# A change to a kernel

A Trainium2 kernel in Tile. Each change is traced through the code before it is run; then its result is given, and at the end why.

## The inputs

From the reference program:

~~~python
D_MODEL = 1024
BATCH = 1
SEQ = 512
DEPTH = 1
GRID_W = 64
CTX_LEN = 256
D_MIX = D_MODEL
D_POOL = D_MIX // 2
POOL_WINDOWS = (2, 4, 8, 16)
POOL_GW = D_POOL // len(POOL_WINDOWS)
D_ATTN = D_MIX - D_POOL
NA_HEADS = 8
NA_HEAD_DIM = D_ATTN // NA_HEADS
NA_KH_MAX = 8
NA_KW = 16
D_IN = D_POOL + 3 * D_ATTN
PEER_HEADS = 8
PEER_NKEYS = 128
PEER_N_EXPERTS = PEER_NKEYS * PEER_NKEYS
PEER_TOPK = 16
PEER_DKEY = 256
PEER_TOKEN_BLOCK = 128
N_MOD = 6
EPS = 1e-6
kernel_name = 'hybrid_pool_natten_peer_dit_layer'
_drawn_inputs = setup_inputs
def setup_inputs(seed: int = 0) -> dict:
    key = jax.random.key(seed)
    ks = jax.random.split(key, 18)
    f32 = jnp.float32
    D = D_MODEL
    def nrm(k, shape, s):
        return jax.random.normal(k, shape, f32) * s
    return {
        'x': nrm(ks[0], (BATCH, SEQ, D), 1.0),
        'c': nrm(ks[1], (BATCH, D), 1.0),
        'ctx': nrm(ks[2], (BATCH, CTX_LEN, D), 1.0),
        'c_ctx': nrm(ks[3], (D,), 1.0),
        'ada_w': nrm(ks[4], (DEPTH, D, N_MOD * D), 0.5 * D ** -0.5),
        'ada_b': nrm(ks[5], (DEPTH, N_MOD * D), 0.01),
        'norm1_g': 1.0 + nrm(ks[6], (DEPTH, D), 0.05),
        'w_in': nrm(ks[7], (DEPTH, D, D_IN), D ** -0.5),
        'pool_w': nrm(ks[8], (DEPTH, len(POOL_WINDOWS), POOL_GW, POOL_GW), POOL_GW ** -0.5),
        'pool_scale': 1.0 + nrm(ks[9], (DEPTH, D_POOL), 0.1),
        'na_rpb': nrm(ks[10], (DEPTH, NA_HEADS, 2 * NA_KH_MAX - 1, 2 * NA_KW - 1), 0.2),
        'w_out': nrm(ks[11], (DEPTH, D_MIX, D), D_MIX ** -0.5),
        'norm2_g': 1.0 + nrm(ks[12], (DEPTH, D), 0.05),
        'peer_wq': nrm(ks[13], (DEPTH, D, PEER_HEADS * PEER_DKEY), D ** -0.5),
        'peer_keys': nrm(ks[14], (DEPTH, PEER_HEADS, 2, PEER_NKEYS, PEER_DKEY // 2), (PEER_DKEY // 2) ** -0.5),
        'peer_u': nrm(ks[15], (DEPTH, PEER_N_EXPERTS, D), D ** -0.5),
        'peer_v': nrm(ks[16], (DEPTH, PEER_N_EXPERTS, D), 0.5),
        'final_g': 1.0 + nrm(ks[17], (D,), 0.05),
    }
def setup_inputs(seed=0):
    import zlib
    import numpy as np
    out = dict(_drawn_inputs(seed))
    spreads = {}
    factors = {'ctx': 2.667, 'ada_b': 4.277, 'norm1_g': 4.156, 'na_rpb': 8.0, 'norm2_g': 2.827}
    for name, (base, spread) in spreads.items():
        noise = np.random.default_rng([zlib.crc32(name.encode()), seed]).standard_normal(out[name].shape)
        drawn = base * np.exp(spread * noise) if base else spread * noise
        out[name] = jnp.asarray(drawn.astype(out[name].dtype))
    for name, factor in factors.items():
        out[name] = (out[name] * factor).astype(out[name].dtype)
    return out
~~~

## The kernel

This version passes the check below.

~~~python
from contextlib import ExitStack
import concourse.bass as bass
import concourse.tile as tile
from concourse import mybir
F32 = mybir.dt.float32
F32R = mybir.dt.float32r
BF = mybir.dt.bfloat16
F16 = mybir.dt.float16
I32 = mybir.dt.int32
U32 = mybir.dt.uint32
AF = mybir.ActivationFunctionType
OP = mybir.AluOpType
AX = mybir.AxisListType
P = 128
D = 1024
KC = D // P
SEQ = 512
CTX = 256
H = 8
NK = 128
TOPK = 16
EPS = 1e-6
NEG = -1e30
TD = 384
NAHEAD = 48
AH0 = 28
TW = 32
NTB = TD // TW
TB = 16
GSCALE = 32768.0
WCH = 4
SIZES = [16 // (a + 1) for a in range(16)]
STARTS = [sum(SIZES[:a]) for a in range(16)]
NCAND = sum(SIZES)
WINDOWS = (2, 4, 8, 16)
def build(tc, A, out, taps=None):
    nc = tc.nc
    es = ExitStack()
    with es:
        _build(tc, nc, es, A, out, taps or {})
def _build(tc, nc, es, A, out, taps):
    PS = bass.MemoryType.PSUM
    persist = es.enter_context(tc.tile_pool(name="persist", bufs=1))
    stream = es.enter_context(tc.tile_pool(name="stream", bufs=1))
    dram = es.enter_context(tc.tile_pool(name="dram", bufs=1, space=bass.MemoryType.DRAM))
    ps1 = es.enter_context(tc.tile_pool(name="ps1", bufs=2, space=PS))
    def tap(name, ap):
        if name in taps:
            nc.sync.dma_start(taps[name], ap)
    act = nc.scalar.activation
    def mm3(o, lh, ll, rh, rl, start, stop):
        nc.tensor.matmul(o, lh, rh, start=start, stop=False)
        nc.tensor.matmul(o, lh, rl, start=False, stop=False)
        nc.tensor.matmul(o, ll, rh, start=False, stop=stop)
    def split(x, hi, lo):
        act(hi, x, AF.Copy)
        nc.vector.tensor_sub(lo, x, hi.bitcast(F32))
    dma_engines = [nc.sync]
    def load_raw(src, eng=None):
        t = stream.tile([P, KC, 256], F32, tag="raw", name="raw", bufs=3)
        (eng or nc.sync).dma_start(t, src)
        return t
    def load_split(src):
        t = load_raw(src)
        hi = stream.tile([P, KC, 256], F32R, tag="whi", name="whi", bufs=2)
        lo = stream.tile([P, KC, 256], F32R, tag="wlo", name="wlo", bufs=2)
        split(t, hi, lo)
        return hi, lo
    identf = persist.tile([P, P], F32, name="identf")
    nc.sync.dma_start(identf, A["ident"])
    small = persist.tile([P, 68], F32, name="small")
    nc.sync.dma_start(small, A["small"])
    g1T, g2T, psc, adab = small[:, 0:8], small[:, 8:16], small[:, 16:20], small[:, 20:68]
    edge = persist.tile([P, 64], F32, name="edge")
    nc.sync.dma_start(edge, A["edge"])
    mhalf = persist.tile([P, 8], F32, name="mhalf")
    nc.vector.memset(mhalf, -0.5)
    xq = [persist.tile([P, D], F32, name=f"xq{t}") for t in range(4)]
    modT = persist.tile([P, 48, 2], F32, name="modT")
    front = ExitStack()
    fp = front.enter_context(tc.tile_pool(name="front", bufs=1))
    psf = front.enter_context(tc.tile_pool(name="psf", bufs=2, space=PS))
    ccr = fp.tile([P, 16], F32, name="ccr")
    nc.sync.dma_start(ccr, A["cc"])
    cc = persist.tile([P, KC, 2], F32, name="cc")
    ccf = cc.rearrange("p k c -> p (k c)")
    et = fp.tile([P, 16], F32, name="et")
    act(et, ccr, AF.Exp, scale=-1.0)
    nc.vector.tensor_scalar_add(et, et, 1.0)
    nc.vector.reciprocal(et, et)
    nc.vector.tensor_mul(ccf, ccr, et)
    ones = persist.tile([P, P], F32, name="ones")
    nc.vector.memset(ones, 1.0)
    def load_ada(c, kp):
        t = stream.tile([P, 2, D], F32, tag="raw", name="awr", bufs=3)
        nc.sync.dma_start(t, A["ada"][c, kp])
        return t
    def ada_pe(c):
        pts = [ps1.tile([P, 512], F32, tag="p1", name="pada") for _ in range(2)]
        for kp in range(4):
            w = load_ada(c, kp)
            for j in range(2):
                k = 2 * kp + j
                for n in range(2):
                    nc.tensor.matmul(pts[n][0:2, :], cc[:, k, :], w[:, j, n * 512:(n + 1) * 512],
                                     start=k == 0, stop=k == KC - 1)
        rows = [fp.tile([2, 512], F32, tag="pr", name="arow", bufs=3) for _ in range(2)]
        for n in range(2):
            act(rows[n], pts[n][0:2, :], AF.Copy)
        pt = psf.tile([P, 512], F32, tag="O", name="pada2")
        for k in range(KC):
            nc.tensor.transpose(pt[:, 2 * k:2 * k + 2], rows[k // 4][:, (k % 4) * P:(k % 4 + 1) * P], identf[0:2, 0:2])
        nc.vector.tensor_add(modT[:, 8 * c:8 * c + 8, :], pt[:, 0:16].rearrange("p (a c) -> p a c", c=2),
                             adab[:, 8 * c:8 * c + 8][:, :, None].to_broadcast([P, 8, 2]))
    def ada_dve(c, pool, tag, bufs):
        acc = pool.tile([P, D], F32, tag=tag, name="aacc", bufs=bufs)
        for kp in range(4):
            w = load_ada(c, kp)
            for j in range(2):
                k = 2 * kp + j
                if k == 0:
                    nc.vector.tensor_scalar(acc, w[:, j, :], cc[:, k, 0:1], None, op0=OP.mult)
                else:
                    nc.vector.scalar_tensor_tensor(acc, w[:, j, :], cc[:, k, 0:1], acc, op0=OP.mult, op1=OP.add)
        return acc
    def ada_col(c, acc):
        pt = ps1.tile([P, 512], F32, tag="p1", name="pcol")
        for k in range(KC):
            nc.tensor.matmul(pt[:, k:k + 1], acc[:, k * P:(k + 1) * P], ones[:, 0:1], start=True, stop=True)
        nc.vector.tensor_add(modT[:, 8 * c:8 * c + 8, 0], pt[:, 0:8], adab[:, 8 * c:8 * c + 8])
    def ada_row(c, acc, row, pool):
        for n in range(2):
            b = pool.tile([1, 512], F32, tag="pr" if pool is fp else "cand", name="brow", bufs=3 if pool is fp else 1)
            hs = slice(n * 512, (n + 1) * 512)
            nc.scalar.dma_start(b, A["ada_b"][c:c + 1, hs])
            nc.vector.tensor_add(acc[0:1, hs], acc[0:1, hs], b)
            pt = ps1.tile([P, 512], F32, tag="p1", name="prow")
            nc.tensor.matmul(pt, ones, acc[:, n * 512:(n + 1) * 512], start=True, stop=True)
            act(row[:, n * 512:(n + 1) * 512], pt, AF.Copy)
    ada_pe(0)
    ada_pe(1)
    for t in range(4):
        nc.scalar.dma_start(xq[t], A["x"][t * P:(t + 1) * P, :])
    cxt = []
    for t in range(2):
        c_ = fp.tile([P, D], F32, tag="cx", name="cx", bufs=2)
        nc.scalar.dma_start(c_, A["ctx"][t * P:(t + 1) * P, :])
        cxt.append(c_)
    am1 = fp.tile([P, KC, 2], F32, name="am1")
    nc.vector.tensor_scalar_add(am1, modT[:, 8:16, :], 1.0)
    nc.vector.tensor_mul(am1, am1, g1T[:, :, None].to_broadcast([P, KC, 2]))
    def rstd_of(x, pool):
        st = pool.tile([P, 2], F32, tag="st", name="st", bufs=4)
        scr = pool.tile([P, D], BF, tag="pool", name="sq", bufs=3)
        act(scr, x, AF.Square, accum_out=st[:, 0:1])
        nc.vector.tensor_scalar(st[:, 1:2], st[:, 0:1], 1.0 / D, EPS, op0=OP.mult, op1=OP.add)
        nc.gpsimd.tensor_tensor(st[:, 0:1], st[:, 1:2], mhalf[:, 0:1], op=OP.pow)
        return st[:, 0:1]
    def norm_T(tiles, a_of, b_of, hi, lo, runs, pool, pst, keep=None):
        n = len(tiles)
        dg = pool.tile([P, 4, P], F32, tag="pr", name="dg", bufs=3)
        for t, x in enumerate(tiles):
            r = rstd_of(x, pool)
            nc.vector.tensor_scalar(dg[:, t, :], identf, r, None, op0=OP.mult)
        for k in range(KC):
            pt = pst.tile([P, 512], F32, tag="T", name="pT")
            for t in range(n):
                nc.tensor.matmul(pt[:, t * P:(t + 1) * P], tiles[t][:, k * P:(k + 1) * P], dg[:, t, :],
                                 start=True, stop=True)
            tmp = pool.tile([P, 512], F32, tag="pr", name="htmp", bufs=3)
            for dst, src in runs:
                act(dst(tmp), src(pt), AF.Identity, bias=b_of(k), scale=a_of(k))
            w = n * P
            nc.vector.tensor_copy(hi[:, k, :w], tmp[:, :w])
            nc.vector.tensor_sub(lo[:, k, :w], tmp[:, :w], hi[:, k, :w].bitcast(F32))
            if keep is not None:
                keep(k, tmp)
    chi = fp.tile([P, KC, CTX], F32R, tag="m8", name="chi", bufs=2)
    clo = fp.tile([P, KC, CTX], F32R, tag="m8", name="clo", bufs=2)
    norm_T(cxt, lambda k: am1[:, k, 1:2], lambda k: modT[:, k, 1:2], chi, clo,
           [(lambda t: t[:, :CTX], lambda p: p[:, :CTX])], fp, psf)
    hhi = persist.tile([P, KC, SEQ], F32R, tag="hhi", name="hhi")
    hlo = persist.tile([P, KC, SEQ], F32R, tag="hlo", name="hlo")
    def edges(t):
        return t.rearrange("p (a c) -> p a c", c=64)[:, ::7, :]
    norm_T(xq, lambda k: am1[:, k, 0:1], lambda k: modT[:, k, 0:1], hhi, hlo,
           [(lambda t: t[:, 64:448], lambda p: p[:, 0:384]),
            (edges, lambda p: p[:, 384:512].rearrange("p (a c) -> p a c", c=64))], fp, psf)
    VN = [fp.tile([P, 512], F32, name=f"vn{t}") for t in range(6)]
    KT = [fp.tile([P, SEQ + CTX], F32, name=f"kT{j}") for j in range(4)]
    QZ = [fp.tile([P, 2, SEQ], F32, name=f"qz{j}") for j in range(4)]
    for j in range(4):
        nc.vector.memset(QZ[j][64:128, 0, :], 0.0)
        nc.vector.memset(QZ[j][0:64, 1, :], 0.0)
    xps = []
    for g in (4, 5, 6, 7, 2, 3, 0, 1):
        whi, wlo = load_split(A["w_in"][g])
        sec, half = divmod(g, 2)
        if sec == 3:
            for t in range(6):
                pt = psf.tile([P, 512], F32, tag="S", name="pz")
                sh, sl = (hhi, hlo) if t < 4 else (chi, clo)
                c0 = (t if t < 4 else t - 4) * P
                for k in range(KC):
                    mm3(pt[:, :256], sh[:, k, c0:c0 + P], sl[:, k, c0:c0 + P], whi[:, k, :], wlo[:, k, :],
                        k == 0, k == KC - 1)
                act(VN[t][:, half * 256:half * 256 + 256], pt[:, :256], AF.Copy)
            continue
        for j in range(2):
            jj = half * 2 + j
            cs = slice(j * P, (j + 1) * P)
            pt = psf.tile([P, 512], F32, tag="S", name="pz")
            for k in range(KC):
                mm3(pt, whi[:, k, cs], wlo[:, k, cs], hhi[:, k, :], hlo[:, k, :], k == 0, k == KC - 1)
            if sec == 2:
                act(KT[jj][:, :SEQ], pt, AF.Copy)
                pc = psf.tile([P, 512], F32, tag="O", name="pz2")
                for k in range(KC):
                    mm3(pc[:, :CTX], whi[:, k, cs], wlo[:, k, cs], chi[:, k, :], clo[:, k, :], k == 0, k == KC - 1)
                act(KT[jj][:, SEQ:], pc[:, :CTX], AF.Copy)
            elif sec == 1:
                for e in range(2):
                    r = slice(e * 64, e * 64 + 64)
                    act(QZ[jj][r, e, 0:384], pt[r, 64:448], AF.Copy, scale=0.125)
                    act(QZ[jj][r, e, 384:512].rearrange("p (a c) -> p a c", c=64), edges(pt[r, :]), AF.Copy, scale=0.125)
            else:
                xp = fp.tile([P, 528], F32, tag="xp", name="xp", bufs=4)
                nc.vector.memset(xp[:, 0:8], 0.0)
                nc.vector.memset(xp[:, 520:528], 0.0)
                act(xp[:, 8:520].rearrange("p (r c) -> p r c", c=64), pt.rearrange("p (c r) -> p r c", r=8), AF.Copy)
                xps.append(xp)
    mixh = persist.tile([P, KC, SEQ], F32R, tag="hhi", name="mixh")
    mixl = persist.tile([P, KC, SEQ], F32R, tag="hlo", name="mixl")
    def pooling(g, x):
        w = WINDOWS[g]
        pw = fp.tile([P, P], F32, tag="pw", name="pw", bufs=2)
        nc.scalar.dma_start(pw, A["pool_w"][g])
        s = fp.tile([P, 528], F32, tag="pool", name="pl", bufs=3)
        nc.vector.tensor_add(s[:, 1:528], x[:, 0:527], x[:, 1:528])
        lo_, hi_ = 1, 528
        step = 1
        while step * 2 < w:
            s2 = fp.tile([P, 528], F32, tag="pool", name="pl", bufs=3)
            a, b = lo_ + step, hi_ - step
            nc.vector.tensor_add(s2[:, a:b], s[:, a - step:b - step], s[:, a + step:b + step])
            s, lo_, hi_, step = s2, a, b, step * 2
        hw = w // 2
        nc.vector.tensor_mul(s[:, 8:8 + hw], s[:, 8:8 + hw], edge[:, g * 16:g * 16 + hw])
        nc.vector.tensor_mul(s[:, 520 - hw:520], s[:, 520 - hw:520], edge[:, g * 16 + 8:g * 16 + 8 + hw])
        po = fp.tile([P, 512], F32, tag="pool", name="po", bufs=3)
        sv = s[:, 8:520].rearrange("p (r c) -> p c r", c=64)
        xv = x[:, 8:520].rearrange("p (r c) -> p c r", c=64)
        pv = po.rearrange("p (c r) -> p c r", r=8)
        for d0, s0, n in ((0, 8, 48), (48, 0, 8), (56, 56, 8)):
            nc.vector.scalar_tensor_tensor(pv[:, d0:d0 + n, :], sv[:, s0:s0 + n, :], 1.0 / w, xv[:, s0:s0 + n, :],
                                           op0=OP.mult, op1=OP.subtract)
        pt = ps1.tile([P, 512], F32, tag="p1", name="pp")
        nc.tensor.matmul(pt, pw, po, start=True, stop=True)
        ps_ = fp.tile([P, 512], F32, tag="pool", name="psd", bufs=3)
        act(ps_, pt, AF.Copy, scale=psc[:, g:g + 1])
        nc.vector.tensor_copy(mixh[:, g, :], ps_)
        nc.vector.tensor_sub(mixl[:, g, :], ps_, mixh[:, g, :].bitcast(F32))
    for g in range(4):
        pooling(g, xps[g])
    g1row = persist.tile([P, D], F32, tag="row", name="g1row")
    ada_row(2, ada_dve(2, fp, "m8", 2), g1row, fp)
    ada_col(3, ada_dve(3, fp, "m8", 2))
    ada_col(4, ada_dve(4, fp, "m8", 2))
    a2 = persist.tile([P, KC], F32, name="a2")
    nc.vector.tensor_scalar_add(a2, modT[:, 32:40, 0], 1.0)
    nc.vector.tensor_mul(a2, a2, g2T)
    btile = []
    for i in range(2):
        b = fp.tile([P, 3, 256], F32, name=f"bt{i}")
        nc.vector.memset(b[:, 1, :], 0.0)
        btile.append(b)
    bts = {}
    def scores(h, b):
        kt, qs = KT[h // 2], QZ[h // 2][:, h % 2, b * P:(b + 1) * P]
        if b == 0:
            bts[h] = btile[h % 2]
            nc.scalar.dma_start(bts[h][:, ::2, :], A["bias"][h].rearrange("b p n -> p b n"))
        bt = bts[h]
        sp = psf.tile([P, 512], F32, tag="S", name="ps")
        if b < 3:
            nc.tensor.matmul(sp[:, 0:256], qs, kt[:, b * P:b * P + 256], start=True, stop=True)
            nc.tensor.matmul(sp[:, 256:512], qs, kt[:, SEQ:SEQ + CTX], start=True, stop=True)
            kb = [b, b + 1, 4, 5]
        else:
            nc.tensor.matmul(sp[:, 0:256], qs, kt[:, SEQ:SEQ + CTX], start=True, stop=True)
            nc.tensor.matmul(sp[:, 256:384], qs, kt[:, 0:P], start=True, stop=True)
            nc.tensor.matmul(sp[:, 384:512], qs, kt[:, 384:512], start=True, stop=True)
            kb = [4, 5, 0, 3]
        pr = fp.tile([P, 512], F32, tag="pr", name="pr", bufs=3)
        st = fp.tile([P, 4], F32, tag="ast", name="ast", bufs=6)
        bias_ap = bt[:, b // 3:b // 3 + 2, :].rearrange("p a n -> p (a n)")
        nc.vector.tensor_tensor_reduce(pr, sp, bias_ap, op0=OP.add, op1=OP.max, scale=1.0,
                                       scalar=-3.0e38, accum_out=st[:, 0:1])
        nc.vector.tensor_scalar(st[:, 1:2], st[:, 0:1], -1.0, None, op0=OP.mult)
        act(pr, pr, AF.Exp, bias=st[:, 1:2], accum_out=st[:, 2:3])
        nc.vector.reciprocal(st[:, 3:4], st[:, 2:3])
        nc.vector.tensor_scalar(pr, pr, st[:, 3:4], None, op0=OP.mult)
        return h, b, pr, kb
    def turn(h, b, pr, kb):
        tp = psf.tile([P, 512], F32, tag="T", name="tp")
        for j in range(4):
            nc.tensor.transpose(tp[:, j * P:(j + 1) * P], pr[:, j * P:(j + 1) * P], identf)
        pT = fp.tile([P, 528], F32, tag="pool", name="pT", bufs=3)[:, :512]
        nc.vector.tensor_copy(pT, tp) if b % 2 else act(pT, tp, AF.Copy)
        return h, b, pT, kb
    ops = {}
    def values(h, b, pT, kb):
        if h % 2 == 0 and b == 0:
            ops[h // 2] = psf.tile([P, 512], F32, tag="O", name="op")
        op = ops[h // 2]
        e = (h % 2) * 64
        for j in range(4):
            nc.tensor.matmul(op[e:e + 64, b * P:(b + 1) * P], VN[kb[j]][:, h * 64:(h + 1) * 64],
                             pT[:, j * P:(j + 1) * P], start=j == 0, stop=j == 3)
        if h % 2 == 1 and b == 3:
            k = 4 + h // 2
            act(mixh[:, k, :], op, AF.Copy)
            nc.vector.tensor_sub(mixl[:, k, :], op, mixh[:, k, :].bitcast(F32))
    q1, q2 = [], []
    for n in range(4 * H + 3):
        if n < 4 * H:
            q1.append(scores(n // 4, n % 4))
        if n >= 1 and q1 and (len(q1) > 2 or n >= 4 * H):
            q2.append(turn(*q1.pop(0)))
        if len(q2) > 1 or (n >= 4 * H and q2):
            values(*q2.pop(0))
    while q1:
        q2.append(turn(*q1.pop(0)))
    while q2:
        values(*q2.pop(0))
    for g in range(4):
        whi, wlo = load_split(A["w_out"][g])
        cs = slice(g * 256, (g + 1) * 256)
        for t in range(4):
            ts_ = slice(t * P, (t + 1) * P)
            pt = psf.tile([P, 512], F32, tag="S", name="po")
            for k in range(KC):
                mm3(pt[:, :256], mixh[:, k, ts_], mixl[:, k, ts_],
                    whi[:, k, :], wlo[:, k, :], k == 0, k == KC - 1)
            tmp = fp.tile([P, 512], F32, tag="pr", name="otmp", bufs=3)
            nc.vector.tensor_mul(tmp[:, :256], pt[:, :256], g1row[:, cs])
            nc.vector.tensor_add(xq[t][:, cs], xq[t][:, cs], tmp[:, :256])
    for t in range(4):
        tap(f"x1_{t}", xq[t])
    hhi = persist.tile([P, KC, SEQ], F32R, tag="hhi", name="h2hi")
    hlo = persist.tile([P, KC, SEQ], F32R, tag="hlo", name="h2lo")
    h2D = persist.tile([P, D], F32, tag="row", name="h2D")
    def keepD(k, tmp):
        pt = psf.tile([P, 512], F32, tag="O", name="pD")
        nc.tensor.transpose(pt[:, 0:P], tmp[:, 384:512], identf)
        act(h2D[:, k * P:(k + 1) * P], pt[:, 0:P], AF.Copy)
    norm_T(xq, lambda k: a2[:, k:k + 1], lambda k: modT[:, 24 + k, 0:1], hhi, hlo,
           [(lambda t: t, lambda p: p)], fp, psf, keepD)
    tap("h2D", h2D)
    front.close()
    late = es.enter_context(tc.tile_pool(name="late", bufs=1))
    ctx_manual = es.enter_context(tc.manual_schedule())
    w_dram = dram.tile([NTB, P, NK, TW], F32, name="w_dram")
    a_dram = dram.tile([NAHEAD // 2, P, 2, TD], F32, name="a_dram")
    srcs = [A["wq"][n] for n in range(8)] + [A["u4"][n] for n in range(NK // 2)]
    raws, parts = {}, {}
    def ld(n):
        if n < len(srcs):
            raws[n] = load_raw(srcs[n])
    def sp_w(n):
        if n < len(srcs):
            hi = stream.tile([P, KC, 256], F32R, tag="whi", name="whi", bufs=2)
            lo = stream.tile([P, KC, 256], F32R, tag="wlo", name="wlo", bufs=2)
            split(raws.pop(n), hi, lo)
            parts[n] = (hi, lo)
    def prod(n, half, cols):
        whi, wlo = parts[n]
        cs = slice(half * P, half * P + P)
        pt = ps1.tile([P, 512], F32, tag="p1", name="pa")
        for k in range(KC):
            mm3(pt[:, :cols], whi[:, k, cs], wlo[:, k, cs], hhi[:, k, :cols], hlo[:, k, :cols], k == 0, k == KC - 1)
        return pt
    route = ExitStack()
    kp = route.enter_context(tc.tile_pool(name="route", bufs=1))
    psk = route.enter_context(tc.tile_pool(name="psk", bufs=2, space=PS))
    rank = kp.tile([P, 32], F32, name="rank")
    nc.sync.dma_start(rank, A["rank"])
    rankb = kp.tile([P, 2, 16], F16, name="rankb")
    nc.vector.tensor_copy(rankb, rank.rearrange("p (a r) -> p a r", r=16))
    SV = [kp.tile([P, 16, 16], F32, name=f"sv{t}") for t in range(4)]
    SI = [kp.tile([P, 16, 16], U32, name=f"si{t}") for t in range(4)]
    TBS = (3, 0, 1, 2)
    score = ExitStack()
    qp = score.enter_context(tc.tile_pool(name="score", bufs=1))
    keyt, qts = {}, {}
    def wq_unit(hp):
        if hp % 2 == 0:
            keyt[hp // 2] = qp.tile([P, 2, NK], F32, tag="keys", name="keys", bufs=4)
            nc.sync.dma_start(keyt[hp // 2], A["keys"][:, hp:hp + 2, :])
        pt = prod(hp // 2, hp % 2, SEQ)
        qts[hp] = qp.tile([P, SEQ], F32, tag="qT", name="pqT", bufs=8)
        act(qts[hp], pt, AF.Copy)
    def topk_unit(q, t):
        sp = psk.tile([P, 512], F32, tag="S", name="psc")
        for j in range(4):
            hp = 4 * q + j
            nc.tensor.matmul(sp[:, j * P:(j + 1) * P], qts[hp][:, t * P:(t + 1) * P], keyt[hp // 2][:, hp % 2, :],
                             start=True, stop=True)
        sc = qp.tile([P, 4, NK], F32, tag="sc", name="sc", bufs=2)
        act(sc, sp.rearrange("p (a n) -> p a n", n=NK), AF.Copy)
        for j in range(4):
            hp = 4 * q + j
            nc.vector.max(SV[t][:, hp, 0:8], sc[:, j, :])
            nc.vector.max_index(SI[t][:, hp, 0:8], SV[t][:, hp, 0:8], sc[:, j, :])
            nc.vector.match_replace(sc[:, j, :], SV[t][:, hp, 0:8], sc[:, j, :], -3.4e38)
            nc.vector.max(SV[t][:, hp, 8:16], sc[:, j, :])
            nc.vector.max_index(SI[t][:, hp, 8:16], SV[t][:, hp, 8:16], sc[:, j, :])
    state = dict(ahead=0, pair=None)
    def ahead_unit():
        i = state["ahead"]
        if i >= NAHEAD:
            return
        state["ahead"] += 1
        n, e = divmod(i, 2)
        if e == 0:
            ld(8 + n + 3)
            sp_w(8 + n + 1)
            state["pair"] = late.tile([P, 2, TD], F32, tag="a2", name="apair", bufs=2)
        pt = prod(8 + n, e, TD)
        act(state["pair"][:, e, :], pt[:, :TD], AF.Gelu)
        if e == 1:
            nc.scalar.dma_start(a_dram[n], state["pair"])
    for n in range(3):
        ld(n)
    sp_w(0)
    for u in range(20):
        if u < 16:
            if u % 2 == 0:
                sp_w(u // 2 + 1)
                ld(u // 2 + 3)
            wq_unit(u)
        else:
            ahead_unit()
        if u >= 4:
            topk_unit((u - 4) // 4, TBS[(u - 4) % 4])
    score.close()
    wp_ = route.enter_context(tc.tile_pool(name="wbuild", bufs=1))
    iota = wp_.tile([P, NK, TB], F16, name="iota")
    nc.gpsimd.iota(iota, pattern=[[1, NK], [0, TB]], base=0, channel_multiplier=0,
                   allow_small_or_imprecise_dtypes=True)
    ED = persist.tile([P, P], I32, name="eD")
    GD = persist.tile([P, P], F32, name="gD")
    slots = {}
    def decode(t):
        sv4 = SV[t].rearrange("p (h s) k -> p h s k", s=2)
        cand = wp_.tile([P, H, NCAND], F32, tag="cand", name="cand", bufs=1)
        for a in range(8):
            n = SIZES[a]
            nc.vector.tensor_add(cand[:, :, STARTS[a]:STARTS[a] + n],
                                 sv4[:, :, 0, a:a + 1].to_broadcast([P, H, n]), sv4[:, :, 1, 0:n])
        nc.vector.tensor_add(cand[:, :, STARTS[8]:], sv4[:, :, 0, 8:16],
                             sv4[:, :, 1, 0:1].to_broadcast([P, H, 8]))
        tv = wp_.tile([P, H, 16], F32, tag="tv", name="tv", bufs=2)
        pos = wp_.tile([P, H, 16], U32, tag="pos", name="pos", bufs=2)
        for h in range(H):
            nc.vector.max(tv[:, h, 0:8], cand[:, h, :])
            nc.vector.max_index(pos[:, h, 0:8], tv[:, h, 0:8], cand[:, h, :])
            nc.vector.match_replace(cand[:, h, :], tv[:, h, 0:8], cand[:, h, :], -3.4e38)
            nc.vector.max(tv[:, h, 8:16], cand[:, h, :])
            nc.vector.max_index(pos[:, h, 8:16], tv[:, h, 8:16], cand[:, h, :])
            if h == 3:
                yield
        ge = wp_.tile([P, H, 16], F32, tag="ge", name="ge", bufs=2)
        gs = wp_.tile([P, H], F32, tag="gs", name="gs", bufs=2)
        nc.vector.tensor_sub(ge, tv, tv[:, :, 0:1].to_broadcast([P, H, 16]))
        act(ge, ge, AF.Exp)
        yield
        sib = wp_.tile([P, H, 2, 16], F16, tag="sib", name="sib", bufs=1)
        nc.vector.tensor_copy(sib.rearrange("p h s k -> p (h s) k"), SI[t])
        dsi = wp_.tile([P, H, 2, 16], F16, tag="dsi", name="dsi", bufs=1)
        nc.vector.tensor_copy(dsi[:, :, :, 0:1], sib[:, :, :, 0:1])
        nc.vector.tensor_sub(dsi[:, :, :, 1:16], sib[:, :, :, 1:16], sib[:, :, :, 0:15])
        posb = wp_.tile([P, H, 16], F16, tag="posb", name="posb", bufs=2)
        nc.vector.tensor_copy(posb, pos)
        B4 = [P, H, 16, 16]
        geb = wp_.tile(B4, F16, tag="ohi", name="geb", bufs=1)
        prd = wp_.tile(B4, F16, tag="G", name="prd", bufs=4)
        def tree(dst):
            n = 8
            while n > 1:
                nc.vector.tensor_add(prd[:, :, :, 0:n], prd[:, :, :, 0:n], prd[:, :, :, n:2 * n])
                n //= 2
            nc.vector.tensor_add(dst, prd[:, :, :, 0], prd[:, :, :, 1])
        nc.vector.tensor_tensor(geb, posb[:, :, :, None].to_broadcast(B4),
                                rankb[:, 0, None, None, :].to_broadcast(B4), op=OP.is_ge)
        nc.vector.tensor_mul(prd, geb, dsi[:, :, 0, None, :].to_broadcast(B4))
        iN = wp_.tile([P, H, 16], F32, tag="iN", name="iN", bufs=2)
        tree(iN)
        nc.vector.tensor_reduce(gs, ge, AX.X, OP.add)
        nc.vector.reciprocal(gs, gs)
        gate = GD.rearrange("p (h k) -> p h k", k=16) if t == 3 else ge
        nc.vector.tensor_mul(gate, ge, gs[:, :, None].to_broadcast([P, H, 16]))
        yield
        nc.vector.tensor_mul(prd, geb, rankb[:, 1, None, None, :].to_broadcast(B4))
        bN = wp_.tile([P, H, 16], F16, tag="bN", name="bN", bufs=2)
        tree(bN)
        nc.vector.tensor_sub(bN, posb, bN)
        yield
        nc.vector.tensor_tensor(geb, bN[:, :, :, None].to_broadcast(B4),
                                iota[:, None, None, 0:16, 0].to_broadcast(B4), op=OP.is_ge)
        nc.vector.tensor_mul(prd, geb, dsi[:, :, 1, None, :].to_broadcast(B4))
        jN = wp_.tile([P, H, 16], F32, tag="jN", name="jN", bufs=2)
        tree(jN)
        if t == 3:
            nc.vector.scalar_tensor_tensor(ED.rearrange("p (h k) -> p h k", k=16), iN, float(NK), jN,
                                           op0=OP.mult, op1=OP.add)
            tap("eD", ED)
            tap("gD", GD)
            yield
            return
        yield
        flat = lambda z: z.rearrange("p h k -> p (h k)")
        tp = psk.tile([P, 512], F32, tag="S", name="ptr")
        for j, z in enumerate((iN, jN, gate)):
            nc.tensor.transpose(tp[:, j * P:(j + 1) * P], flat(z), identf)
        sl = kp.tile([P, 4, P], F16, name=f"sl{t}")
        act(sl[:, 0:2, :], tp[:, 0:256].rearrange("p (a n) -> p a n", n=P), AF.Copy)
        gT = wp_.tile([P, P], F32, tag="gT", name="gT", bufs=2)
        act(gT, tp[:, 256:384], AF.Copy, scale=GSCALE)
        nc.vector.tensor_copy(sl[:, 2, :], gT)
        nc.vector.tensor_sub(sl[:, 3, :], gT, sl[:, 2, :])
        slots[t] = sl
    BSH = [P, NK, TB]
    stgs = {}
    def wbatch_dve(t, tb):
        sl = slots[t]
        def bc(m):
            return sl[:, m, None, tb * TB:(tb + 1) * TB].to_broadcast(BSH)
        ohi = wp_.tile(BSH, F16, tag="ohi", name="ohi", bufs=1)
        ohj = wp_.tile(BSH, F16, tag="ohj", name="ohj", bufs=2)
        nc.vector.tensor_tensor(ohi, iota, bc(0), op=OP.is_equal)
        nc.vector.tensor_tensor(ohj, iota, bc(1), op=OP.is_equal)
        G = []
        for m in range(2):
            gm = wp_.tile(BSH, F16, tag="G", name="gm", bufs=4)
            nc.vector.tensor_mul(gm, ohi, bc(2 + m))
            G.append(gm)
        return t, tb, ohj, G
    def wbatch_pe(t, tb, ohj, G):
        w, b = divmod(tb * TB, TW)
        if b == 0:
            stgs[0] = wp_.tile([P, NK, TW], F32, tag="stg", name="stg", bufs=2)
        stg = stgs[0]
        for q in range(TB // 4):
            wp = psk.tile([P, 4, P], F32, tag="W", name="wp", bufs=4)
            for x in range(4):
                for m in range(2):
                    nc.tensor.matmul(wp[:, x, :], ohj[:, :, q * 4 + x], G[m][:, :, q * 4 + x],
                                     start=m == 0, stop=m == 1)
            o0 = b + q * 4
            act(stg[:, :, o0:o0 + 4], wp.rearrange("p t i -> p i t"), AF.Copy, scale=1.0 / GSCALE)
        if b + TB == TW:
            nc.scalar.dma_start(w_dram[t * (P // TW) + w], stg)
    def wphase():
        pend = None
        for t in (0, 1, 2):
            for tb in range(P // TB):
                nxt = wbatch_dve(t, tb)
                if pend is not None:
                    wbatch_pe(*pend)
                pend = nxt
                yield
        wbatch_pe(*pend)
        yield
    for t in TBS:
        for _ in decode(t):
            ahead_unit()
    g2row = late.tile([P, D], F32, name="g2row")
    nstep = 3 * P // TB + 1
    for x, _ in enumerate(wphase()):
        while state["ahead"] < NAHEAD and (NAHEAD - state["ahead"]) > (NAHEAD - AH0) * (nstep - 1 - x) // nstep:
            ahead_unit()
    ada_row(5, ada_dve(5, wp_, "stg", 2), g2row, wp_)
    route.close()
    mp = es.enter_context(tc.tile_pool(name="mainp", bufs=1))
    psa = es.enter_context(tc.tile_pool(name="psa", bufs=1, space=PS))
    acc = [[psa.tile([P, 512], F32, name=f"acc{t}_{c}") for c in range(2)] for t in range(TD // P)]
    accD = mp.tile([P, D], F32, name="accD")
    nc.vector.memset(accD, 0.0)
    dots = persist.tile([P, P], F32, name="dots")
    wD = persist.tile([P, P], F32, name="wD")
    grows = {}
    gops = [("u", s) for s in range(P)] + [("v", s) for s in range(P)]
    def g_issue(m):
        if m < len(gops):
            kind, s = gops[m]
            r = mp.tile([P, D], F32, tag="gr", name="gr", bufs=4)
            nc.gpsimd.indirect_dma_start(out=r, out_offset=None, in_=A[kind],
                                         in_offset=bass.IndirectOffsetOnAxis(ap=ED[:, s:s + 1], axis=0))
            grows[m] = r
    def g_use(m):
        kind, s = gops[m]
        r = grows.pop(m)
        if kind == "u":
            j = mp.tile([P, D], BF, tag="junk", name="junk", bufs=1)
            nc.vector.scalar_tensor_tensor(j, r, 1.0, h2D, op0=OP.mult, op1=OP.mult, accum_out=dots[:, s:s + 1])
            if s % 16 == 15:
                c = slice(s - 15, s + 1)
                act(wD[:, c], dots[:, c], AF.Gelu)
                nc.vector.tensor_mul(wD[:, c], wD[:, c], GD[:, c])
        else:
            nc.vector.scalar_tensor_tensor(accD, r, wD[:, s:s + 1], accD, op0=OP.mult, op1=OP.add)
    na, nf = NAHEAD // WCH, (NK - NAHEAD) // WCH
    order = []
    ia = 0
    for f in range(nf):
        order.append(na + f)
        while ia < na and (ia + 1) * nf <= (f + 1) * na:
            order.append(ia)
            ia += 1
    order += list(range(ia, na))
    seq = [g * WCH + c for g in order for c in range(WCH)]
    fresh = [i // 2 for i in seq if i >= NAHEAD and i % 2 == 0]
    nxt_raw = {n: fresh[x + 2] if x + 2 < len(fresh) else None for x, n in enumerate(fresh)}
    wts, vrs, aps, avals, was, vs = {}, {}, {}, {}, {}, {}
    def m_w(x):
        if x < NK and x % WCH == 0:
            i = seq[x]
            wt = mp.tile([P, NTB, WCH, TW], F32, tag="wt", name="wt", bufs=2)
            nc.sync.dma_start(wt, w_dram[:, :, i:i + WCH, :].rearrange("b j i t -> j b i t"))
            for c in range(WCH):
                wts[i + c] = wt[:, :, c, :]
    def m_va(x):
        if x < NK and x % 2 == 0:
            i = seq[x]
            vr = mp.tile([P, 2, D], F32, tag="vraw", name="vraw", bufs=2)
            nc.sync.dma_start(vr, A["v"][i * P:(i + 2) * P, :].rearrange("(a p) d -> p a d", p=P))
            ap_ = None
            if i < NAHEAD:
                ap_ = late.tile([P, 2, TD], F32, tag="a2", name="apair2", bufs=2)
                nc.sync.dma_start(ap_, a_dram[i // 2])
            for e in range(2):
                vrs[i + e] = vr[:, e, :]
                if ap_ is not None:
                    avals[i + e] = ap_[:, e, :]
    def m_u(x):
        if x < NK and seq[x] >= NAHEAD and seq[x] % 2 == 0:
            n = seq[x] // 2
            if 8 + n not in raws:
                ld(8 + n)
            if nxt_raw[n] is not None and 8 + nxt_raw[n] not in raws:
                ld(8 + nxt_raw[n])
            if 8 + n not in parts:
                sp_w(8 + n)
    def m_a(x):
        if x < NK and seq[x] >= NAHEAD:
            i = seq[x]
            pt = prod(8 + i // 2, i % 2, TD)
            avals[i] = mp.tile([P, TD], F32, tag="a1", name="a1", bufs=3)
            act(avals[i], pt[:, :TD], AF.Gelu)
    def m_b(x):
        if x < NK:
            i = seq[x]
            wa = mp.tile([P, TD], F32, tag="wa", name="wa", bufs=2)
            wah = mp.tile([P, TD], F32R, tag="wah", name="wah", bufs=2)
            wal = mp.tile([P, TD], F32R, tag="wal", name="wal", bufs=2)
            nc.vector.tensor_mul(wa.rearrange("p (b t) -> p b t", t=TW),
                                 avals.pop(i).rearrange("p (b t) -> p b t", t=TW), wts.pop(i))
            vh = mp.tile([P, D], F32R, tag="vh", name="vh", bufs=2)
            vl = mp.tile([P, D], F32R, tag="vl", name="vl", bufs=2)
            act(wah, wa, AF.Copy)
            act(vh, vrs[i], AF.Copy)
            nc.vector.tensor_sub(vl, vrs.pop(i), vh.bitcast(F32))
            nc.vector.tensor_sub(wal, wa, wah.bitcast(F32))
            was[i] = (wah, wal)
            vs[i] = (vh, vl)
    def m_c(x):
        i = seq[x]
        wah, wal = was.pop(i)
        vh, vl = vs.pop(i)
        for t in range(TD // P):
            ts_ = slice(t * P, (t + 1) * P)
            for c in range(2):
                cs = slice(c * 512, (c + 1) * 512)
                mm3(acc[t][c], wah[:, ts_], wal[:, ts_], vh[:, cs], vl[:, cs], x == 0, x == NK - 1)
    gm = 0
    for m in range(3):
        g_issue(m)
    m_w(0)
    m_va(0)
    m_u(0)
    m_va(2)
    m_a(0)
    m_u(1)
    m_u(2)
    m_a(1)
    m_b(0)
    for x in range(NK):
        m_w(x + 4)
        m_va(x + 4)
        m_u(x + 3)
        m_a(x + 2)
        m_b(x + 1)
        while gm < len(gops) and gm * NK < (x + 1) * len(gops):
            g_issue(gm + 3)
            g_use(gm)
            gm += 1
        m_c(x)
    fgrow = mp.tile([P, 2, D], F32, tag="vraw", name="fgrow", bufs=2)[:, 0, :]
    nc.sync.dma_start(fgrow, bass.AP(tensor=A["fg"].tensor, offset=A["fg"].offset, ap=[[0, P], [1, D]]))
    for t in (3, 0, 1, 2):
        y = mp.tile([P, D], F32, tag="gr", name="y", bufs=4)
        if t == 3:
            nc.vector.tensor_mul(y, accD, g2row)
        else:
            for c in range(2):
                cs = slice(c * 512, (c + 1) * 512)
                nc.vector.tensor_mul(y[:, cs], acc[t][c], g2row[:, cs])
        nc.vector.tensor_add(y, y, xq[t])
        o = mp.tile([P, D], F32, tag="gr", name="o", bufs=4)
        r = rstd_of(y, mp)
        nc.vector.scalar_tensor_tensor(o, y, r, fgrow, op0=OP.mult, op1=OP.mult)
        nc.sync.dma_start(out[t * P:(t + 1) * P, :], o)
def _orders():
    import numpy as np
    tp = np.concatenate([np.arange(64, 448), np.arange(0, 64), np.arange(448, 512)])
    col, row = tp // 8, tp % 8
    return row * 64 + col
def _layout(inp):
    import numpy as np
    n = {k: np.asarray(v) for k, v in inp.items()}
    perm = _orders()
    f = np.float32
    def cols(w, g):
        return w.reshape(KC, P, -1, g).transpose(2, 1, 0, 3)
    def colv(v):
        return v.reshape(-1, P).T
    ql = np.arange(P)[:, None]
    kl = np.arange(256)[None, :]
    rpb = n["na_rpb"][0]
    dr = kl % 8 - ql % 8 + 7
    bias = np.full((H, 2, P, 256), NEG, f)
    dc = kl // 8 - ql // 8
    ok = (dc >= 0) & (dc < 16)
    qi, ki = np.nonzero(ok)
    bias[:, 0, qi, ki] = rpb[:, dr[qi, ki], (dc - 8 + 15)[qi, ki]]
    qc = np.where(ql < 64, ql // 8, 56 + (ql - 64) // 8)
    kc = np.where(kl < 128, kl // 8, 48 + (kl - 128) // 8)
    ok = (ql < 64) == (kl < 128)
    qi, ki = np.nonzero(ok)
    bias[:, 1, qi, ki] = rpb[:, dr[qi, ki], (kc - qc + 15)[qi, ki]]
    edge = np.ones((4, 16), f)
    for g, w in enumerate(WINDOWS):
        for t in range(w // 2):
            edge[g, t] = w / (t + w // 2)
            p = SEQ - w // 2 + t
            edge[g, 8 + t] = w / (SEQ - (p - w // 2))
    rank = np.zeros((2, 16), f)
    rank[0] = STARTS
    rank[1, 1:] = SIZES[:-1]
    small = np.zeros((P, 68), f)
    small[:, 0:8] = colv(n["norm1_g"][0])
    small[:, 8:16] = colv(n["norm2_g"][0])
    small[:, 16:20] = colv(n["pool_scale"][0])
    small[:, 20:68] = colv(n["ada_b"][0])
    cc = np.stack([colv(n["c"][0]), colv(n["c_ctx"])], axis=2).reshape(P, 16)
    a = {
        "x": n["x"][0][perm],
        "ctx": n["ctx"][0],
        "cc": cc,
        "small": small,
        "edge": np.broadcast_to(edge.reshape(1, 64), (P, 64)),
        "rank": np.broadcast_to(rank.reshape(1, 32), (P, 32)),
        "ident": np.eye(P, dtype=f),
        "ada": n["ada_w"][0].reshape(4, 2, P, 6, D).transpose(3, 0, 2, 1, 4),
        "ada_b": n["ada_b"][0].reshape(6, D),
        "w_in": cols(n["w_in"][0], 256),
        "w_out": cols(n["w_out"][0], 256),
        "wq": cols(n["peer_wq"][0], 256),
        "pool_w": n["pool_w"][0],
        "bias": bias,
        "keys": n["peer_keys"][0].reshape(16, NK, P).transpose(2, 0, 1),
        "u4": n["peer_u"][0].reshape(NK // 2, 256, KC, P).transpose(0, 3, 2, 1),
        "u": n["peer_u"][0],
        "v": n["peer_v"][0],
        "fg": n["final_g"].reshape(1, D),
    }
    return {k: np.ascontiguousarray(v) for k, v in a.items()}, perm
def make(arrays, taps=()):
    import concourse.bacc as _bacc
    nc = _bacc.Bacc("TRN2", target_bir_lowering=False, num_devices=1)
    A = {k: nc.dram_tensor("in_" + k, v.shape, mybir.dt.from_np(v.dtype), kind="ExternalInput").ap()
         for k, v in arrays.items()}
    out = nc.dram_tensor("out_0", (SEQ, D), F32, kind="ExternalOutput").ap()
    T = {k: nc.dram_tensor(k, s, dt, kind="ExternalOutput").ap() for k, s, dt in taps}
    with tile.TileContext(nc) as tc:
        build(tc, A, out, T)
    return nc
def kernel(**inputs):
    import numpy as np
    from concourse.bass_utils import run_bass_kernel_spmd as _run
    arrays, perm = _layout(inputs)
    nc = make(arrays)
    r = _run(nc, [{"in_" + k: v for k, v in arrays.items()}], core_ids=[0])
    got = r.results[0]["out_0"]
    res = np.empty((1, SEQ, D), np.float32)
    res[0, perm] = got
    return res
~~~

## The check

Each version is built for the chip and then run in the instruction-level simulator with its race detector on. The run must end, and the outputs must be finite and agree with the reference within bounds. A version can fail by a data race, a semaphore race, a deadlock, NaN or inf, wrong values, a read of memory that it has not written, or a refusal by the build. The simulator fills memory that was never written with NaN and refuses most reads of bytes that still belong to an earlier tile. Tile gives a tile its slot at its first write; tiles of one tag take their slots in the order in which the code first writes them, while other ready work may be reordered; a deadlock over slots is found when the kernel is built.

## Change 1, to the kernel above

~~~diff
--- before.py
+++ after.py
@@ -400,6 +400,15 @@
         pt = prod(hp // 2, hp % 2, SEQ)
         qts[hp] = qp.tile([P, SEQ], F32, tag="qT", name="pqT", bufs=8)
         act(qts[hp], pt, AF.Copy)
+    def top16(rows):
+        for o in (0, 8):
+            for v, x, r in rows:
+                nc.vector.max(v[:, o:o + 8], r)
+            for v, x, r in rows:
+                nc.vector.max_index(x[:, o:o + 8], v[:, o:o + 8], r)
+            if o == 0:
+                for v, x, r in rows:
+                    nc.vector.match_replace(r, v[:, 0:8], r, -3.4e38)
     def topk_unit(q, t):
         sp = psk.tile([P, 512], F32, tag="S", name="psc")
         for j in range(4):
@@ -408,13 +417,7 @@
                              start=True, stop=True)
         sc = qp.tile([P, 4, NK], F32, tag="sc", name="sc", bufs=2)
         act(sc, sp.rearrange("p (a n) -> p a n", n=NK), AF.Copy)
-        for j in range(4):
-            hp = 4 * q + j
-            nc.vector.max(SV[t][:, hp, 0:8], sc[:, j, :])
-            nc.vector.max_index(SI[t][:, hp, 0:8], SV[t][:, hp, 0:8], sc[:, j, :])
-            nc.vector.match_replace(sc[:, j, :], SV[t][:, hp, 0:8], sc[:, j, :], -3.4e38)
-            nc.vector.max(SV[t][:, hp, 8:16], sc[:, j, :])
-            nc.vector.max_index(SI[t][:, hp, 8:16], SV[t][:, hp, 8:16], sc[:, j, :])
+        top16([(SV[t][:, 4 * q + j, :], SI[t][:, 4 * q + j, :], sc[:, j, :]) for j in range(4)])
     state = dict(ahead=0, pair=None)
     def ahead_unit():
         i = state["ahead"]
@@ -462,14 +465,8 @@
                              sv4[:, :, 1, 0:1].to_broadcast([P, H, 8]))
         tv = wp_.tile([P, H, 16], F32, tag="tv", name="tv", bufs=2)
         pos = wp_.tile([P, H, 16], U32, tag="pos", name="pos", bufs=2)
-        for h in range(H):
-            nc.vector.max(tv[:, h, 0:8], cand[:, h, :])
-            nc.vector.max_index(pos[:, h, 0:8], tv[:, h, 0:8], cand[:, h, :])
-            nc.vector.match_replace(cand[:, h, :], tv[:, h, 0:8], cand[:, h, :], -3.4e38)
-            nc.vector.max(tv[:, h, 8:16], cand[:, h, :])
-            nc.vector.max_index(pos[:, h, 8:16], tv[:, h, 8:16], cand[:, h, :])
-            if h == 3:
-                yield
+        top16([(tv[:, h, :], pos[:, h, :], cand[:, h, :]) for h in range(H)])
+        yield
         ge = wp_.tile([P, H, 16], F32, tag="ge", name="ge", bufs=2)
         gs = wp_.tile([P, H], F32, tag="gs", name="gs", bufs=2)
         nc.vector.tensor_sub(ge, tv, tv[:, :, 0:1].to_broadcast([P, H, 16]))
@@ -580,7 +577,6 @@
     for x, _ in enumerate(wphase()):
         while state["ahead"] < NAHEAD and (NAHEAD - state["ahead"]) > (NAHEAD - AH0) * (nstep - 1 - x) // nstep:
             ahead_unit()
-    ada_row(5, ada_dve(5, wp_, "stg", 2), g2row, wp_)
     route.close()
     mp = es.enter_context(tc.tile_pool(name="mainp", bufs=1))
     psa = es.enter_context(tc.tile_pool(name="psa", bufs=1, space=PS))
@@ -674,15 +670,37 @@
             nc.vector.tensor_sub(wal, wa, wah.bitcast(F32))
             was[i] = (wah, wal)
             vs[i] = (vh, vl)
-    def m_c(x):
-        i = seq[x]
-        wah, wal = was.pop(i)
-        vh, vl = vs.pop(i)
-        for t in range(TD // P):
+    def m_c(x, tbs):
+        wah, wal = was[seq[x]]
+        vh, vl = vs[seq[x]]
+        for t in tbs:
             ts_ = slice(t * P, (t + 1) * P)
             for c in range(2):
                 cs = slice(c * 512, (c + 1) * 512)
                 mm3(acc[t][c], wah[:, ts_], wal[:, ts_], vh[:, cs], vl[:, cs], x == 0, x == NK - 1)
+    def ada_late(x):
+        kp_, r = divmod(x - 16, 4)
+        if r == 0 and 0 <= kp_ < 4:
+            w = mp.tile([P, 2, D], F32, tag="vraw", name="awl", bufs=2)
+            nc.sync.dma_start(w, A["ada"][5, kp_])
+            for j in range(2):
+                k = 2 * kp_ + j
+                if k == 0:
+                    nc.vector.tensor_scalar(g2row, w[:, j, :], cc[:, k, 0:1], None, op0=OP.mult)
+                else:
+                    nc.vector.scalar_tensor_tensor(g2row, w[:, j, :], cc[:, k, 0:1], g2row, op0=OP.mult, op1=OP.add)
+        if x == 34:
+            for n in range(2):
+                hs = slice(n * 512, (n + 1) * 512)
+                b = mp.tile([1, 512], F32, tag="junk", name="brow", bufs=1)
+                nc.sync.dma_start(b, A["ada_b"][5:6, hs])
+                nc.vector.tensor_add(g2row[0:1, hs], g2row[0:1, hs], b)
+                pt = ps1.tile([P, 512], F32, tag="p1", name="prow")
+                nc.tensor.matmul(pt, ones, g2row[:, hs], start=True, stop=True)
+                act(g2row[:, hs], pt, AF.Copy)
+    gcost = [2 if i >= NAHEAD else 1 for i in seq]
+    gtot = sum(gcost[:-3])
+    gdone = 0
     gm = 0
     for m in range(3):
         g_issue(m)
@@ -701,11 +719,17 @@
         m_u(x + 3)
         m_a(x + 2)
         m_b(x + 1)
-        while gm < len(gops) and gm * NK < (x + 1) * len(gops):
+        ada_late(x)
+        gdone += gcost[x]
+        while gm < len(gops) and gm * gtot < gdone * len(gops):
             g_issue(gm + 3)
             g_use(gm)
             gm += 1
-        m_c(x)
+        if x < NK - 2:
+            m_c(x, (0, 1, 2))
+    for t in range(TD // P):
+        for x in (NK - 2, NK - 1):
+            m_c(x, (t,))
     fgrow = mp.tile([P, 2, D], F32, tag="vraw", name="fgrow", bufs=2)[:, 0, :]
     nc.sync.dma_start(fgrow, bass.AP(tensor=A["fg"].tensor, offset=A["fg"].offset, ap=[[0, P], [1, D]]))
     for t in (3, 0, 1, 2):
~~~

### Trace

1. The hunks in order.
 - `top16(rows)` is new: `max`, `max_index` and `match_replace` per row, in rounds.
 - `topk_unit` calls it on 4 rows of `sc`, into `SV[t]` and `SI[t]`.
 - `decode` calls it on 8 rows of `cand` (tag "cand", bufs=1), into `tv` and `pos`. The yield moves from `h == 3` to after the call.
 - `ada_row(5, ada_dve(5, wp_, "stg", 2), g2row, wp_)` goes away. It used tags "raw", "stg", "cand" and "p1".
 - `m_c(x, tbs)` no longer pops and takes a list of token blocks.
 - `ada_late(x)` is new: tiles of tag "vraw" (bufs=2) and "junk" (bufs=1), one "p1" bank, and `g2row`.
 - `gcost`, `gtot` and `gdone` repace the gathers.
 - The tail runs positions 126 and 127 by token block.

2. Does `top16` keep each row's values? For o=0, row r gets `max` into `v[:, 0:8]`, then `max_index` reads v and r, then `match_replace(r, v[:, 0:8], r, -3.4e38)`. For o=8, `max` and `max_index` run on the replaced row. Per row this is the old sequence, and the rows are disjoint slices. Slices `[P,8]` of `[P,16]` keep shape and dtype (`SI` and `pos` are U32). Each instruction pairs with its own match values, so none is split by the regrouping. This closes.

3. Does `decode` still give the same number of yields? One yield went and one came, so each `for _ in decode(t): ahead_unit()` makes as many `ahead_unit` calls. `cand` is complete before the call, and `ge` reads `tv` after it. This closes.

4. Removal of the early `ada_row(5, ...)`. `g2row` now gets its first write at x=16 and is read first in the tail `tensor_mul(y, accD, g2row)`. The "stg" and "cand" tiles vanish with their readers. The "raw" tag (bufs=3) loses four `awr` tiles, all of which were read at once. Raws 33 and 34 stay outstanding from the ahead phase, and `m_u(0)` loads 32 into the third slot. `m_u(2)` then loads 35, for which the unread tile 32 or, after its split, tile 33 gives room. No tile is starved.

5. `m_c` without pop. `was[seq[x]]` and `vs[seq[x]]` are filled by `m_b(x)`, one trip earlier. Tags wah, wal, vh and vl have bufs=2. At x=126, `m_b(127)` takes the slots of position 125, whose last reader `m_c(125, ...)` came at x=125. Positions 126 and 127 then hold both slots until the tail. At x=127, `m_b(128)` does nothing. Each `acc[t][c]` fills its own bank, sees `start` at x=0 and `stop` at x=127, and the tail runs 126 before 127 for each t. This closes.

6. Gather pacing. With na=12 and nf=20, `order` ends with group 11, since f=19 allows (11+1)*20=240 <= 240. So seq ends 44, 45, 46, 47, each of cost 1. The total is 80*2+48=208 and gtot=208-3=205. At x=124 gdone is 205, so the loop runs to gm=256; all gathers finish before the tail. First trip: gdone=2, so `gm*205 < 512` gives gm=0,1,2. `g_issue(gm+3)` precedes `g_use(gm)`, so four "gr" tiles are live with bufs=4. All u entries precede the v entries. This closes.

7. The "junk" tile at x=34. `b` is `[1, 512]` F32, 2048 bytes per partition, equal to `[P, D]` BF. The previous `j` has no reader after its write. The half is read by `tensor_add` before the next b. The matmul uses `ones` and `g2row[:, hs]`, both F32 in SBUF, and `act` overwrites `g2row` after the matmul has read it. Values: eight k chunks are summed as in `ada_dve`. This closes.

8. The "vraw" tag in `ada_late`. Can its tile get one of two slots at x=16? The existing rotation by hand:
 - x=12: `m_va(16)` writes pair 16/17.
 - x=14: `m_va(18)` writes pair 18/19.
 - x=16: `m_va(20)` writes pair 20/21. It needs the slot of pair 16/17, whose last readers are in `m_b(17)`, printed just after in the same trip. The sync DMA waits, while ACT and VectorE can go on: the `sp_w` work between splits a raw tile requested at an earlier `m_u`. This resolves.

9. Then `ada_late(16)` runs: divmod(0, 4) gives kp_=0, r=0. It makes `w` of tag "vraw" and issues `nc.sync.dma_start(w, A["ada"][5, kp_])`. The two slots now belong to pair 18/19 and pair 20/21. Pair 18/19 is read by `act(vh, vrs[i], AF.Copy)` and `tensor_sub(vl, vrs.pop(i), ...)` in `m_b(18)` at x=17 and `m_b(19)` at x=18. Pair 20/21 is read later still. So the DMA of `w` waits for `m_b(19)`.

10. Who waits for `w`? `nc.vector.tensor_scalar(g2row, w[:, j, :], ...)` stands in trip 16 on VectorE. The `tensor_sub` of `m_b(18)` and `m_b(19)` stands in trips 17 and 18 on the same engine. The Trainium skill (PSUM page) states that the VectorE queue is strict FIFO. In printed order the cycle is: `tensor_scalar` waits for the DMA of `w`; the DMA waits for the release of pair 18/19; the release waits for `tensor_sub(vl, ...)` of `m_b(19)`; that one waits behind `tensor_scalar`.

11. Could the scheduler put `m_b(18)` and `m_b(19)` ahead of `tensor_scalar`? Freely scheduled code could, and then `w` would load and the cycle would vanish. This region is entered through `es.enter_context(tc.manual_schedule())`, which is not closed before the main loop. Its implementation is not printed, though its name says that the written order is kept. The rest of the region fits that reading: `qT` with bufs=8 reuses the slot of hp-8 only after its topk units, "whi" reuses after `m_a`, "gr" has exactly four live. Each slot wait there is met by work that stands earlier, or, for "vraw", by work on engines other than the waiting DMA queue with no consumer of the new tile in between. `ada_late` alone places a consumer before the release it needs.

12. Other trips: x=20, 24 and 28 repeat the pattern with pairs 22/23, 26/27 and 30/31 in place of 18/19. The first is enough. The tail's `fgrow` in "vraw" comes after all `m_b` calls and would be fine.

13. Weighing. The top-16 regrouping, the pacing, the split tail and the late row sum all keep their values. The one fault is a third live tile in a two-slot tag whose consumer precedes the last readers of the tile to be evicted. Under the written order it is a cycle on every run, found at build or as a hang. The remaining doubt is whether manual scheduling allows VectorE work to move past the stalled instruction. The forecast is a deadlock over the "vraw" slots at x=16.

Verdict before the run: it deadlocks (chance of passing: 11 in 100).

### Result

The version deadlocked.

~~~text
DeadlockException: Deadlock detected!
Tile gr_7843 (needed by I-7846, InstDMACopy from kernel.py::594) is waiting for a slot of tag 'gr' (without tag= or offset=, a tile's tag is its name) of pool 'mainp' (bufs=4); all of that tag's slots are held by gr_7693, gr_7760, gr_7766, gr_7837.
Tile awl_7833 (needed by I-7834, InstDMACopy from kernel.py::685) is waiting for a slot of tag 'vraw' of pool 'mainp' (bufs=2); all of that tag's slots are held by vraw_7640, vraw_7792.
If the tiles on a line above must be live at the same time, raise bufs= for their tag or give some of them another tag.
  line 827, in kernel: nc = make(arrays)
  line 820, in make: with tile.TileContext(nc) as tc:
~~~

## Trying a fix

Steps 9 and 10 found it: `awl_7833` waits for a "vraw" slot, and `vraw_7640` and `vraw_7792` hold both. `gr_7843` is a consequence of stalled VectorE. One repair is to use a slot freed by earlier work; after `sp_w`, "raw" has one at all four loads.

~~~diff
--- before.py
+++ after.py
@@ -682,6 +682,5 @@
         kp_, r = divmod(x - 16, 4)
         if r == 0 and 0 <= kp_ < 4:
-            w = mp.tile([P, 2, D], F32, tag="vraw", name="awl", bufs=2)
-            nc.sync.dma_start(w, A["ada"][5, kp_])
+            w = load_ada(5, kp_)
             for j in range(2):
                 k = 2 * kp_ + j
~~~

Tag "raw" has three slots. After every `sp_w` in `m_u` only two loaded raws remain, so `load_ada` at x=16, 20, 24 and 28 takes one whose readers are printed earlier, and its own readers follow at once. Shape, 8192 bytes and values stay the same, so no space is added. The risk is a second fault hidden by the first: the "junk" tile at x=34 or the split tail. Both look ordered, so passing is likely. Chance of passing: 88 in 100.

The patched version passed the check.

The pass confirms that moving the load to "raw" clears both waits and that the check finds no second fault behind them; the patched version was not run on a chip. It cures the fault, adds no needless order and keeps the change. "After every `sp_w` in `m_u` only two loaded raws remain" is false at the end: `nxt_raw` gives None for the last two fresh pairs, so fewer remain. At the four loads two do.

## Why change 1 failed

The deciding rule is that the work that releases a slot must not wait, directly or behind another instruction on an in-order engine, for a consumer of the new tile. It comes from the code and the message, with the in-order VectorE queue from the Trainium skill's PSUM page. Before the change, "vraw" served only `m_va` in the loop, and row 5 was summed before the loop through "raw".

On a chip. The build stops while the instructions are being ordered, so no program exists and nothing reaches a chip.

The trace in hindsight. The forecast was right. Steps 9 and 10 decided it. Step 4 is false in "is read first in the tail": `scalar_tensor_tensor` in `ada_late(16)` already reads `g2row` as its accumulator for k=1, and the matmul at x=34 reads it too. Step 1 is false in "one "p1" bank": the x=34 branch makes two tiles of that tag, one for each half. Step 8 is false in "the `sp_w` work between": in trip 16 the only `m_u` call is `m_u(19)`, and `seq[19]` is odd, so it splits nothing; the wait resolves all the same, through `m_b(17)`. Step 11 guessed from the name of `manual_schedule()`, which is not printed, that written order holds; the deadlock supports it. The 208, 205 and 256 of step 6 recount correctly. No second fault was named, and the patched version showed none. That trips 20, 24 and 28 would repeat the cycle was not run alone.

To carry over. When a load is added to a tag that an in-order loop already prefetches into, count the tiles live at that point and check that no reader of the one to be evicted stands behind a consumer of the new tile on the same engine, or waits for such a consumer through another engine.
